# A change to a kernel

A Trainium2 kernel in raw Bass for eight cores. Each change is traced through the code before it is run; then its result is given, and at the end why.

## The inputs

From the reference program:

~~~python
D_MODEL = 1024
BATCH = 1
SEQ = 1024
DEPTH = 1
CHUNK = 64
PLE_DIM = 256
EPS = 1e-6
A_HEADS = 8
A_HEAD_DIM = 64
A_WIDTH = A_HEADS * A_HEAD_DIM
A_LOOKBACK = 8
A_BAND = A_LOOKBACK + 1
REL_CLIP = 128
N_REL = 2 * REL_CLIP + 1
B_HEADS = 4
B_KEY_DIM = 128
B_VAL_DIM = 128
B_QK_WIDTH = B_HEADS * B_KEY_DIM
B_V_WIDTH = B_HEADS * B_VAL_DIM
CONV_WIDTH = 4
B_CONV_CH = 2 * B_QK_WIDTH + B_V_WIDTH
D_FF = ((8 * D_MODEL // 3 + 255) // 256) * 256
N_BRANCH = 2
SPLIT_A = 3 * A_WIDTH
SPLIT_CONV = SPLIT_A + B_CONV_CH
SPLIT_Z = SPLIT_CONV + B_V_WIDTH
SPLIT_BETA = SPLIT_Z + B_HEADS
SPLIT_DECAY = SPLIT_BETA + B_HEADS
D_IN = SPLIT_DECAY + N_BRANCH * D_MODEL
kernel_name = "hybrid_chunked_attn_gated_deltanet_block"
_drawn_inputs = setup_inputs
def setup_inputs(seed: int = 0) -> dict:
    key = jax.random.key(seed)
    ks = jax.random.split(key, 24)
    f32 = jnp.float32
    def nrm(k, shape, scale):
        return jax.random.normal(k, shape, f32) * scale
    def gain(k, shape):
        return 1.0 + 0.1 * jax.random.normal(k, shape, f32)
    x = jax.random.normal(ks[0], (BATCH, SEQ, D_MODEL), f32)
    p = jax.random.normal(ks[1], (DEPTH, BATCH, SEQ, PLE_DIM), f32)
    g_mix = gain(ks[2], (DEPTH, D_MODEL))
    w_in = nrm(ks[3], (DEPTH, D_MODEL, D_IN), D_MODEL ** -0.5)
    conv_w = nrm(ks[4], (DEPTH, CONV_WIDTH, B_CONV_CH), CONV_WIDTH ** -0.5)
    a_log = jnp.log(jax.random.uniform(ks[5], (DEPTH, B_HEADS), f32, 1.0, 16.0))
    dt = jnp.exp(jax.random.uniform(ks[6], (DEPTH, B_HEADS), f32,
                                    np.log(1e-3), np.log(1e-1)))
    dt_bias = dt + jnp.log(-jnp.expm1(-dt))
    rel_bias = nrm(ks[7], (DEPTH, A_HEADS, N_REL), 0.1)
    w_onorm = gain(ks[8], (DEPTH, B_VAL_DIM))
    w_branch_a = nrm(ks[9], (DEPTH, A_WIDTH, D_MODEL), A_WIDTH ** -0.5)
    w_branch_b = nrm(ks[10], (DEPTH, B_V_WIDTH, D_MODEL), B_V_WIDTH ** -0.5)
    w_out = nrm(ks[11], (DEPTH, D_MODEL, D_MODEL), D_MODEL ** -0.5)
    g_ffn = gain(ks[12], (DEPTH, D_MODEL))
    w_gate_up = nrm(ks[13], (DEPTH, D_MODEL, 2 * D_FF), D_MODEL ** -0.5)
    w_down = nrm(ks[14], (DEPTH, D_FF, D_MODEL), D_FF ** -0.5)
    g_ple = gain(ks[15], (DEPTH, D_MODEL))
    w_ple_gate = nrm(ks[16], (DEPTH, D_MODEL, D_MODEL), D_MODEL ** -0.5)
    w_ple_proj = nrm(ks[17], (DEPTH, PLE_DIM, D_MODEL), PLE_DIM ** -0.5)
    g_final = gain(ks[18], (D_MODEL,))
    return {"x": x, "p": p, "g_mix": g_mix, "w_in": w_in, "conv_w": conv_w,
            "a_log": a_log, "dt_bias": dt_bias, "rel_bias": rel_bias, "w_onorm": w_onorm,
            "w_branch_a": w_branch_a, "w_branch_b": w_branch_b, "w_out": w_out,
            "g_ffn": g_ffn, "w_gate_up": w_gate_up, "w_down": w_down,
            "g_ple": g_ple, "w_ple_gate": w_ple_gate, "w_ple_proj": w_ple_proj,
            "g_final": g_final}
def setup_inputs(seed=0):
    import zlib
    import numpy as np
    out = dict(_drawn_inputs(seed))
    spreads = {}
    factors = {'rel_bias': 8.0, 'g_ple': 3.601}
    for name, (base, spread) in spreads.items():
        noise = np.random.default_rng([zlib.crc32(name.encode()), seed]).standard_normal(out[name].shape)
        drawn = base * np.exp(spread * noise) if base else spread * noise
        out[name] = __import__('jax').numpy.asarray(drawn.astype(out[name].dtype))
    for name, factor in factors.items():
        out[name] = (out[name] * factor).astype(out[name].dtype)
    return out
~~~

## The kernel

This version passes the check below. Parts that the changes do not touch are left out, as marked.

~~~python
import numpy as np
import concourse.bass as bass
from concourse import mybir
from contextlib import ExitStack
CORES, P, D = 8, 128, 1024
S = 1024
KT = D // P
HALF = KT // 2
TILES = S // P
OWN = S - P
A_HEADS, A_DIM, LOOKBACK, REL_CLIP, CHUNK = 8, 64, 8, 128, 64
PAIRS = A_HEADS // 2
WINDOW = 5 * P
OLD = S - WINDOW
HALFW = WINDOW // 2
VALUE_TILES = WINDOW // P
BANK = 512
# ... lines 18 to 36 left out
THIRDS = ((0, OLD), (OLD, OLD + HALFW), (OLD + HALFW, S))
class Job:
    def __init__(self, kind, pieces, tokens=None, feature=None):
        self.kind, self.pieces, self.tokens, self.feature = kind, pieces, tokens, feature
        self.width = BANK if tokens is None else tokens[1] - tokens[0]
OWN_ORDER = (("conv_q", 0), ("key", 0), ("conv_q", 1), ("key", 1), ("query", 0), ("conv_q", 2), ("key", 2), ("query", 1),
             ("conv_q", 3), ("key", 3), ("query", 2), ("query", 3))
def early_jobs():
# ... lines 45 to 57 left out
    for kind, f in OWN_ORDER:
        if kind == "conv_q":
            held(kind, FEATS + f, ((S - Q_COLS, S),))
        else:
            held(kind, f, THIRDS[1:] if kind == "key" else ((OWN, S),))
# ... lines 63 to 109 left out
for _name, _i in _order:
    _b = job_of(_name).pieces[_i][0]
    _ends_block, _ends_job = _last_use[_b] == (_name, _i), _i == len(job_of(_name).pieces) - 1
    if _ends_block or _ends_job:
        _count += 1
        MARKED.add((_name, _i))
# ... lines 116 to 149 left out
    last = before(w_slot, n)[0]
# ... lines 151 to 170 left out
ATTENTION_SLOTS = A_HEADS + 2
# ... lines 172 to 195 left out
LAST_THIRD = {JOBS[j].feature: n for n, j in enumerate(CONV_JOBS) if JOBS[j].tokens[1] == S}
CONV_FEATURES = [JOBS[j].feature for j, job in enumerate(JOBS)
                 if job.kind == "conv_q" or job.kind == "conv" and job.tokens[1] == S]
# ... lines 199 to 214 left out
def stages():
# ... lines 216 to 269 left out
    last = c0 + 3 * (TILES - 1)
# ... lines 271 to 273 left out
    for n, step in enumerate((c0 + 10, c0 + 16, last + 3, ATTENTION0 - 1)):
        put(step, "bias", n)
# ... lines 276 to 309 left out
def hybrid_block(nc, x_t, x_own, p_t, blocks, consts_d, params_d, gains_d, bias_d, out_d, gc_rows):
    f32, f32r = mybir.dt.float32, mybir.dt.float32r
    ALU, ACT, AX = mybir.AluOpType, mybir.ActivationFunctionType, mybir.AxisListType
    ctx = ExitStack()
    with ctx:
# ... lines 315 to 319 left out
        h_new = at("h_new", [P, 2, KT, WINDOW], f32r, 24 * K)
        x_sb = at("x_sb", [P, KT, S], f32, 64 * K)
        sq = [at(f"sq{k}", [P, S], f32, (96 + 4 * k) * K) for k in range(KT)]
        SQUARES_BY_DVE = (2, 5)
        SQUARE_SUMS = ((0, 1, 2), (2, 3, 3), (0, 2, 3), (4, 5, 4), (6, 7, 6))
        bd_rows = at("bd_rows", [16, S], f32, 144 * K)
# ... lines 326 to 328 left out
        rstd = at("rstd", [P, S], f32, 160 * K)
        kvb = at("kvb", [P, TILES, FEATS, P], f32, 64 * K)
        convin = [at(f"convin{n}", [P, PAD + S], f32, 96 * K + 4128 * n) for n in range(2)]
        cq = at("cq", [P, Q_COLS], f32, 100.5 * K)
        va_tok = at("va_tok", [P, 5, PAIRS * P], f32, 104 * K)
        ka = at("ka", [P, PAIRS, WINDOW], f32, 8 * K)
        qa = at("qa", [P, PAIRS, P], f32, 18 * K)
# ... lines 336 to 354 left out
        bias = at("bias", [P, A_HEADS, WINDOW], f32, 128 * K)
        gate_sb = at("gate_sb", [P, 2 * D], f32, 148 * K)
        z_sb = at("z_sb", [P, BANK], f32, 156 * K)
        z_unit = at("z_unit", [P, BANK], f32, 158 * K)
        sc = [at(f"sc{n}", [P, WINDOW], f32, 96 * K + 2560 * n) for n in range(2)]
        pr = [at("pr0", [P, WINDOW], f32, 101 * K), at("pr1", [P, WINDOW], f32, 118 * K)]
        prT = [at("prT0", [P, WINDOW], f32, 118 * K + 2560), at("prT1", [P, WINDOW], f32, 114 * K)]
        y_tok = [at(f"y_tok{n}", [P, BANK], f32, (124 + 2 * n) * K) for n in range(2)]
# ... lines 363 to 365 left out
        prod = [at(f"prod{n}", [P, BANK], f32, (96 + 2 * n) * K) for n in range(2)]
# ... lines 367 to 372 left out
        sig = [at(f"sig{n}", [P, BANK], f32, (144 + 2 * n) * K) for n in range(2)]
# ... lines 374 to 389 left out
        nmax, row_sum, r_sum = tiny("nmax", 2), tiny("row_sum", 4), tiny("r_sum", 2)
# ... lines 391 to 399 left out
        def w_part(n, a):
# ... lines 401 to 403 left out
            if s < EARLY_W + MID_W:
                s -= EARLY_W
                return h_new[:, a, 2 * s:2 * s + 2, 0:BANK]
            if s == OLD_W:
                return w_old[a][:, :]
            return w_late[s - EARLY_W - MID_W][a][:, :]
        def w_columns(n, a, part):
            w = w_part(n, a)
            return w[:, part, :] if EARLY_W <= w_slot(n) < EARLY_W + MID_W else w[:, part * BANK:(part + 1) * BANK]
        def raw_block(n):
            r = raw[raw_slot(n)][:, :]
            return r.rearrange("p (k n) -> p k n", k=2) if EARLY_W <= w_slot(n) < EARLY_W + MID_W else r
        ident = consts[:, C_IDENT:C_IDENT + P]
        ones = consts[:, C_ONES:C_ONES + P]
        cum = consts[:, C_CUM:C_CUM + P]
        decay_mask = consts[:, C_MASK:C_MASK + P]
        onorm = consts[:, C_ONORM:C_ONORM + P]
        fold = consts[0:16, C_FOLD:C_FOLD + 8]
        eps_col = params[:, P_EPS:P_EPS + 1]
        acc2 = ctx.enter_context(nc.psum_tensor("acc2", [P, 2 * BANK], f32))
        pair_a = ctx.enter_context(nc.psum_tensor("pair_a", [P, 2 * BANK], f32))
        one2 = ctx.enter_context(nc.psum_tensor("one2", [P, 2 * BANK], f32))
        pair_b = ctx.enter_context(nc.psum_tensor("pair_b", [P, 2 * BANK], f32))
# ... lines 427 to 432 stand in the diff
            return bank.rearrange("p (m i) -> p m i", i=n)
        tok_ps, kk_ps = by_head(one2[:, :]), by_head(pair_b[:, :])
        turn_ps, state_ps = by_head(one[0]), by_head(one[1])
        kq_ps, q_ps = by_head(pair_b[:, 0:BANK]), by_head(pair_b[:, BANK:2 * BANK])
        n32_ps = [blocks_of(pair_a[:, n * BANK:n * BANK + BANK // 2], SUB) for n in range(2)]
        u32_ps = [blocks_of(pair_a[:, n * BANK + BANK // 2:(n + 1) * BANK], SUB) for n in range(2)]
        n64_ps = u64_ps = blocks_of(pair_b[:, 0:BANK], 64)
        def sem(name):
            return ctx.enter_context(nc.semaphore(name))
        def sems(names):
            return [sem(n) for n in names.split()]
        params_loaded, consts_loaded, own_loaded, p_loaded, out_stored = sems(
            "params_loaded consts_loaded own_loaded p_loaded out_stored")
        x_loaded = [sem(f"x_loaded{k}") for k in range(KT)]
        raw_loaded = [sem(f"raw_loaded{s}") for s in range(RAW + len(MORE_AT) + len(ONCE_AT))]
        mask_loaded = [sem(f"mask_loaded{s}") for s in range(2)]
        gain_loaded = [sem(f"gain_loaded{n}") for n in range(3)]
        gcb_loaded = [sem(f"gcb_loaded{s}") for s in range(2)]
        bias_loaded = [sem(f"bias_loaded{n}") for n in range(A_HEADS // 2)]
        gc_stored = sem("gc_stored")
        hi_made, lo_made, multiplied, emptied_dve, emptied_act = sems(
            "hi_made lo_made multiplied emptied_dve emptied_act")
        h_hi_made, h_lo_made, sq_act, sq_added, sum_ready, rstd_made, rows_made, cols_ready, cols_read = sems(
            "h_hi_made h_lo_made sq_act sq_added sum_ready rstd_made rows_made cols_ready cols_read")
        wg_zeroed, wg_hi, wg_made, g8_ready = sems("wg_zeroed wg_hi wg_made g8_ready")
        rate_made, decay_in, decay_ln, g_made, gc_ready, gc_read, gct_ready, gct_made, gc_done, gdiff_made = sems(
            "rate_made decay_in decay_ln g_made gc_ready gc_read gct_ready gct_made gc_done gdiff_made")
        tap_made, conv_made, silu_made = sems("tap_made conv_made silu_made")
        tok_ready, kk_ready, squares_made, ss_made, r_made, cb_made, dec_made, kdec_made, aT_made, diag_made, ck_made = sems(
            "tok_ready kk_ready squares_made ss_made r_made cb_made dec_made kdec_made aT_made diag_made ck_made")
        tt_made, inv_made, spread_made, spread_pool, t64_made, n32_ready, ns32_made, u32_ready, t32_made, n64_ready, ns64_made, u64_ready, tt_final = sems(
            "tt_made inv_made spread_made spread_pool t64_made n32_ready ns32_made u32_ready t32_made n64_ready ns64_made u64_ready tt_final")
        v_ready, vtok_made, ks_ready, R_made, tr_ready, w_made, ds_ready, kept_made, state_made = sems(
            "v_ready vtok_made ks_ready R_made tr_ready w_made ds_ready kept_made state_made")
        kq_ready, q_made, pT_made, qs_ready, oq_made, gamq_made, o_made, o_inv_made, o_normed, yb_made = sems(
            "kq_ready q_made pT_made qs_ready oq_made gamq_made o_made o_inv_made o_normed yb_made")
        sc_ready, sc_read, max_made, pr_made, prT_ready, prT_made, oa_ready, ya_made = sems(
            "sc_ready sc_read max_made pr_made prT_ready prT_made oa_ready ya_made")
        yT_ready, yT_hi, yT_lo, merged_made, mT_ready, mT_hi, mT_lo = sems(
            "yT_ready yT_hi yT_lo merged_made mT_ready mT_hi mT_lo")
        x_made, x_sq, xg_made, hT_ready, hT_hi, hT_lo, rstdx_made = sems(
            "x_made x_sq xg_made hT_ready hT_hi hT_lo rstdx_made")
        sil_made, hid_made, hidT_ready, hidT_hi, hidT_lo, p_hi, p_lo, sig_made, out_act, out_dve, merge_read, gate_made, z_made, quarter_ready = sems(
            "sil_made hid_made hidT_ready hidT_hi hidT_lo p_hi p_lo sig_made out_act out_dve merge_read gate_made z_made quarter_ready")
        def lo_wait(eng, n):
            eng.wait_ge(lo_made, n + 1)
        def make_hi(act, n):
            act.wait_ge(raw_loaded[raw_slot(n)], 16 * (RAW_BEFORE[n][1] + 1))
            if W_BEFORE[n] is not None:
                act.wait_ge(multiplied, mark_before(n))
            nc.scalar.activation(w_part(n, 0), raw_block(n), ACT.Copy).then_inc(hi_made, 1)
        def make_lo(dve, n):
            dve.wait_ge(hi_made, n + 1)
            nc.vector.tensor_tensor(w_part(n, 1), raw_block(n), w_part(n, 0).bitcast(f32), ALU.subtract).then_inc(lo_made, 1)
        class Ahead:
            def __init__(self, make):
                self.make, self.next = make, 0
# ... lines 490 to 503 left out
        def tile_of(t):
            return slice(t * P, (t + 1) * P)
        def window(tokens):
            return slice(tokens[0] - OLD, tokens[1] - OLD)
        def half_of(c):
            return slice(c * BANK, (c + 1) * BANK)
# ... lines 510 to 515 left out
        def mats(r):
            return slice(ROUND * r, ROUND * (r + 1))
        def quarter(n):
            return slice(SUB * n, SUB * (n + 1))
        def tap(f, w):
            return params[:, P_CONV + CONV * f + w:P_CONV + CONV * f + w + 1]
        def moved(buf, s):
            return buf[:, PAD - s:PAD - s + S].rearrange("p (t i) -> p t i", i=P)
        LOWER, UPPER = slice(0, 64), slice(64, P)
        block = ctx.enter_context(nc.Block())
        @block.sync
        def _(sp):
# ... lines 528 to 533 left out
            for n in RAW_ORDER:
                last = RAW_BEFORE[n][0]
                if n in MORE_AT:
# ... lines 537 to 539 left out
                    else:
                        sp.wait_ge(sc_read, (4, 4, 5, A_HEADS, A_HEADS)[s])
# ... lines 542 to 562 left out
        def _(pool):
# ... lines 564 to 567 left out
            def add_gc(h):
                src = gc_rows.rearrange("(t h) i -> h t i", h=B_HEADS)[h].unsqueeze(0).to_broadcast([P, TILES, P])
                pool.wait_ge(mask_loaded[h % 2], 16 * (h // 2 + 1))
                pool.dma_start(gcb[h % 2][:, :, :], src, accum_op=ALU.add).then_inc(gcb_loaded[h % 2], 16)
# ... lines 572 to 608 left out
        def _(act):
# ... lines 610 to 630 left out
            for k in range(KT):
# ... lines 632 to 634 left out
                A(h_new[:, 0, k, :], x_sb[:, k, OLD:S], ACT.Copy, scale=gain).then_inc(h_hi_made, 1)
# ... lines 636 to 639 left out
            A(rstd[:, :], pair_b[:, :], ACT.Ln, bias=eps_col, scale=1.0 / D)
# ... lines 641 to 663 left out
            for step in range(ATTENTION0):
# ... lines 665 to 667 left out
                for name, n in STAGES[step]:
# ... lines 669 to 678 left out
                    if name == "decay":
# ... lines 680 to 685 left out
                        A(lb[:, :], sp_a[:, :], ACT.Ln, bias=1.0)
                        A(sp_b[:, :], sp_b[:, :], ACT.Ln, bias=1.0).then_inc(decay_ln, 1)
                    if name == "cum":
                        log_exp()
                        act.wait_ge(gc_ready, 1)
                        A(gc_sb[:, :], one[1][:, 0:MATS], ACT.Copy).then_inc(gc_read, 1)
                        A(neg_gc[:, :], one[1][:, 0:MATS], ACT.Copy, scale=-1.0)
                        A(gam[:, :], one[1][:, 0:MATS], ACT.Exp).then_inc(gc_read, 1)
                        A(g_end[:, :], one[1][:, MATS:2 * MATS], ACT.Exp).then_inc(gc_read, 1)
                    if name == "gc":
                        act.wait_ge(gct_ready, 1)
                        A(gc_t[:, :], pair_b[0:MATS, 0:P], ACT.Copy).then_inc(gct_made, 1)
# ... lines 698 to 705 left out
                    if name == "norm":
                        log_exp()
                        act.wait_ge(ss_made, n + 1)
                        A(of_head(ln_ss, n), of_head(ss, n), ACT.Ln, bias=eps_col)
# ... lines 710 to 712 left out
                    if name == "prep":
# ... lines 714 to 717 left out
                        A(dec7[:, n, :], gcb[n % 2][:, own, :], ACT.Exp, bias=col(neg_gc, own, n))
                        for t in range(TILES):
                            last = A(gcb[n % 2][:, t, :], gcb[n % 2][:, t, :], ACT.Exp, bias=col(c_b, t, n))
# ... lines 721 to 745 left out
                    if name == "n64":
                        act.wait_ge(n64_ready, n + 1)
                        A(Ns64[UPPER, :, :], n64_ps[UPPER, :, :], ACT.Copy).then_inc(ns64_made, 1)
                    if name == "u64":
                        act.wait_ge(u64_ready, n + 1)
                        A(aT_all[LOWER, mats(n), UPPER], u64_ps[LOWER, :, :], ACT.Copy).then_inc(tt_final, 1)
# ... lines 752 to 761 left out
                    if name == "kq":
# ... lines 763 to 766 left out
                        A(ln_q[:, :], ssq[:, :], ACT.Ln, bias=eps_col)
# ... lines 768 to 775 left out
                    if name == "bias":
                        act.wait_ge(tr_ready, (3, 5, TILES, TILES)[n])
                        if n == A_HEADS // 2 - 1:
                            act.wait_ge(ds_ready, TILES - 1)
                        two = slice(2 * n, 2 * n + 2)
                        act.dma_start(bias[:, two, :], bias_d[:, two, :]).then_inc(bias_loaded[n], 16)
                    if name == "osum":
                        act.wait_ge(o_made, 1)
                        log_exp()
                        square_sums(o_sb, oq, sso)
                        A(ln_o[:, :], sso[:, :], ACT.Ln, bias=eps_col, scale=1.0 / B_DIM)
# ... lines 787 to 796 left out
            for u in range(ATTENTION_SLOTS):
                if u < A_HEADS:
                    act.wait_ge(max_made, u + 1)
                    if u >= 2:
                        act.wait_ge(prT_ready, u - 1)
                    A(pr[u % 2][:, :], sc[u % 2][:, :], ACT.Exp, bias=nmax[:, u % 2:u % 2 + 1],
                      accum_out=row_sum[:, u % 4:u % 4 + 1]).then_inc(pr_made, 1)
                if u == A_HEADS - 1:
                    act.wait_ge(yT_ready, 1)
                    A(yT[1][0][:, :, :], by_head(pair_a[:, half_of(1)]), ACT.Copy).then_inc(yT_hi, 1)
                if 1 <= u <= A_HEADS:
                    act.wait_ge(prT_ready, u)
                    if u >= 3:
                        act.wait_ge(oa_ready, u - 2)
                    A(prT[1 - u % 2][:, :], pair_b[:, 0:WINDOW], ACT.Copy).then_inc(prT_made, 1)
                if u == 2:
                    A(z_unit[:, :], z_unit[:, :], ACT.Ln, bias=1.0)
# ... lines 814 to 822 left out
            act.wait_ge(sc_read, A_HEADS)
# ... lines 824 to 826 left out
            act.wait_ge(prT_ready, A_HEADS)
# ... lines 828 to 834 left out
            A(yT[0][0][:, :, :], by_head(pair_a[:, half_of(0)]), ACT.Copy).then_inc(yT_hi, 1)
# ... lines 836 to 839 left out
            round_half(mT[0], 0, pair_b[:, half_of(0)], mT_ready, 1, mT_hi)
            ahead.to(makeable(last_block(("branch_a", 0))))
            round_half(mT[0], 1, pair_b[:, half_of(1)], mT_ready, 2, mT_hi)
# ... lines 843 to 845 left out
            def squares(n, c):
# ... lines 847 to 850 left out
                if c == 0:
                    A(ss_eps[:, n:n + 1], ssx[:, 2 * n:2 * n + 1], ACT.Identity, bias=eps_col, scale=1.0 / D)
                    act.drain()
            def own_rstd(n):
                A(ln_x[:, n:n + 1], ssx[:, 2 * n + 1:2 * n + 2], ACT.Ln, bias=ss_eps[:, n:n + 1], scale=1.0 / D)
# ... lines 856 to 858 left out
            round_half(hT[0], 0, pair_a[:, half_of(0)], hT_ready, 1, hT_hi)
            squares(0, 0)
            ahead.to(makeable(last_block(("out", 0))))
            round_half(hT[0], 1, pair_a[:, half_of(1)], hT_ready, 2, hT_hi)
# ... lines 863 to 868 left out
            for i in range(GROUPS + 1):
# ... lines 870 to 875 left out
                if i >= 1:
# ... lines 877 to 880 left out
                    A(hidT[v % 2][0][:, :, :], one[v % 2][:, 0:GROUP].rearrange("p (k n) -> p k n", k=2), ACT.Copy
# ... lines 882 to 885 left out
            round_half(hT[0], 0, one[0][:, :], hT_ready, 3, hT_hi)
            ahead.to(last_block(("ple", 1), HALF))
            round_half(hT[0], 1, one[1][:, :], hT_ready, 4, hT_hi)
# ... lines 889 to 895 left out
            def quarter_of(q):
                return slice(BANK + q * GROUP, BANK + (q + 1) * GROUP)
# ... lines 898 to 904 left out
            A(ss_eps[:, 2:3], ssx[:, 4:5], ACT.Identity, bias=eps_col, scale=1.0 / D)
            job_done(act, ("ple", 1))
            A(sig[1][:, GROUP:], one[0][:, 0:GROUP], ACT.Sigmoid, scale=rstd_x[:, 1:2]).then_inc(sig_made, 1)
# ... lines 908 to 910 left out
            A(ss_eps[:, 3:4], ssx[:, 5:6], ACT.Identity, bias=ss_eps[:, 2:3], scale=1.0 / D)
# ... lines 912 to 916 left out
            A(ln_x[:, 2:3], ssx[:, 6:7], ACT.Ln, bias=ss_eps[:, 3:4], scale=1.0 / D)
# ... lines 918 to 923 left out
        def _(dve):
            V = nc.vector
            TTs, STT, TS = V.tensor_tensor, V.scalar_tensor_tensor, V.tensor_scalar
# ... lines 927 to 933 left out
            def add_squares(n):
# ... lines 935 to 937 left out
                TTs(sq[a][:, :], sq[a][:, :], sq[b][:, :], ALU.add).then_inc(sq_added, 1)
            ahead.to(0)
            for k in range(KT):
                gain = params[:, P_GMIX + k:P_GMIX + k + 1]
                dve.wait_ge(h_hi_made, 2 * k + 1)
                STT(h_old[1][:, k, :], x_sb[:, k, 0:OLD], gain, h_old[0][:, k, :].bitcast(f32), ALU.mult, ALU.subtract
                    ).then_inc(h_lo_made, 1)
                dve.wait_ge(h_hi_made, 2 * k + 2)
                STT(h_new[:, 1, k, :], x_sb[:, k, OLD:S], gain, h_new[:, 0, k, :].bitcast(f32), ALU.mult, ALU.subtract
# ... lines 947 to 952 left out
            def taps(buf, f):
# ... lines 954 to 956 left out
                for s in range(1, CONV):
                    if s > 1:
                        dve.drain()
                    last = STT(dst, moved(buf, s), tap(f, CONV - 1 - s), dst, ALU.mult, ALU.add)
                return last
            def taps_of_query(dst, src, f):
                dve.drain()
                last = TS(dst, src[:, Q_COLS - P:], tap(f, CONV - 1), None, ALU.mult)
                for s in range(1, CONV):
                    dve.drain()
                    last = STT(dst, src[:, Q_COLS - P - s:Q_COLS - s], tap(f, CONV - 1 - s), dst, ALU.mult, ALU.add)
                return last
            def empty(j):
# ... lines 970 to 975 left out
                elif job.kind == "key":
                    TTs(ka[:, f, window(job.tokens)], src, norm, ALU.mult).then_inc(emptied_dve, 1)
                else:
# ... lines 979 to 983 left out
                    else:
                        dst = qa[:, f, :]
                    V.tensor_copy(dst, more)
                    dve.drain()
                    TTs(dst, src, dst, ALU.add).then_inc(emptied_dve, 1)
                    if job.kind == "query":
                        dve.drain()
                        TTs(dst, dst, norm, ALU.mult)
            def finish_query(j):
                f = JOBS[j].feature
                dve.drain()
                TTs(cq[:, :], cq[:, :], rstd[:, S - Q_COLS:S], ALU.mult)
                taps_of_query(qb[:, f - FEATS, :], cq[:, :], f).then_inc(conv_made, 1)
            dve.wait_ge(rstd_made, 1)
            for buf in convin:
                V.memset(buf[:, 0:PAD], 0.0)
            empty(0)
            dve.wait_ge(g8_ready, 1)
            TTs(bd_rows[:, :], one2[0:16, :], rstd[0:16, :], ALU.mult).then_inc(rows_made, 1)
# ... lines 1003 to 1013 stand in the diff
            raw_d = gates8[:, :].rearrange("p (t c) -> p t c", c=8)[:, :, 4:8]
            g4 = g_log[:, :].rearrange("p (t c) -> p t c", c=4)
            b4 = beta[:, :].rearrange("p (t c) -> p t c", c=4)
            for step in range(ATTENTION0):
                if step < RECURSION0:
                    ahead.to(weights_by(step - 1))
                for name, n in STAGES[step]:
                    if name == "decay":
                        dve.wait_ge(cols_ready, 1)
                        V.tensor_copy(gates8[:, :], one[0][:, 0:64])
                        V.tensor_copy(rstd_tok[:, :], one[0][:, 64:104])
                        TS(neg_own[:, :], one[0][:, 96:104], -1.0, None, ALU.mult).then_inc(cols_read, 1)
                        dve.drain()
                        bias4 = params[:, P_DTB:P_DTB + 4].unsqueeze(1).to_broadcast([P, TILES, 4])
                        TTs(raw_d, raw_d, bias4, ALU.add)
                        dve.drain()
                        TS(g4, raw_d, 0.0, None, ALU.max)
                        TS(b4, raw_d, -1.0, None, ALU.mult)
# ... lines 1032 to 1035 left out
                    if name == "rates":
                        dve.wait_ge(decay_ln, 1)
                        TS(beta[:, :], sp_a[:, :], 1.0, None, ALU.add)
                        TTs(g_log[:, :], g_log[:, :], sp_b[:, :], ALU.add)
# ... lines 1040 to 1043 left out
                        STT(g4, g4, -1.0, per_head, ALU.mult, ALU.mult).then_inc(g_made, 1)
                    if name == "ends":
                        dve.wait_ge(gc_read, 3)
                        TTs(gdiff[:, :], one[1][:, MATS:2 * MATS], gc_sb[:, :], ALU.subtract).then_inc(gdiff_made, 1)
                        TS(ngam[:, :], gam[:, :], -1.0, None, ALU.mult)
                        dve.drain()
                        STT(lb[:, :], gc_sb[:, :], -1.0, lb[:, :], ALU.mult, ALU.subtract)
                    if name == "ss":
                        dve.wait_ge(squares_made, n + 1)
                        V.tensor_reduce(of_head(ss, n), squared[:, :, :], AX.X, ALU.add).then_inc(ss_made, 1)
# ... lines 1054 to 1087 left out
                    if name == "ks":
# ... lines 1089 to 1091 left out
                        for h in range(B_HEADS):
                            last = STT(R[:, h, :], state_ps[:, h, :], col(ngam, n, h), kvb[:, n, h, :],
                                       ALU.mult, ALU.add)
# ... lines 1095 to 1098 left out
                    if name == "ds":
# ... lines 1100 to 1103 left out
                        elif n < TILES - 1:
                            dve.wait_ge(kept_made, n)
                            TTs(state[:, :, :], kept[:, :, :], state_ps, ALU.add).then_inc(state_made, 1)
                    if name == "pq":
                        dve.wait_ge(q_made, 1)
                        TS(rq[:, :], rq[:, :], B_DIM ** -0.5, None, ALU.mult)
                        for h in range(B_HEADS):
                            last = STT(pT[:, h, :], kq_ps[:, h, :], col(rk, TILES - 1, h), dec7[:, h, :],
# ... lines 1112 to 1115 left out
                    if name == "osum":
                        dve.wait_ge(oq_made, 1)
                        for h in range(B_HEADS):
                            last = STT(o_sb[:, h, :], state_ps[:, h, :], rq[:, h:h + 1], oq[:, h, :], ALU.mult, ALU.add)
                        last.then_inc(o_made, 1)
                    if name == "onorm":
                        dve.wait_ge(o_inv_made, 1)
                        for h in range(B_HEADS):
                            last = STT(o_sb[:, h, :], o_sb[:, h, :], ro[:, h:h + 1], onorm, ALU.mult, ALU.mult)
# ... lines 1125 to 1128 left out
                    if JOBS[j].kind == "conv_q":
                        finish_query(j)
                ahead.to(weights_by(step - 1))
                for j in ENDED[step]:
                    if not EMPTIED_BY_ACT[j]:
                        empty(j)
            def gated_b(c):
                job_done(dve, ("branch_b", c))
                dve.wait_ge(gate_made, c + 1)
                TTs(prod[c][:, :], acc[c][:, :], gate_sb[:, half_of(2 + c)], ALU.mult).then_inc(merge_read, 1)
            for u in range(ATTENTION_SLOTS):
                if u + 1 < A_HEADS:
                    biased(u + 1)
                if u == ATTENTION_SLOTS - 1:
                    gated_b(0)
                if u >= 2:
                    v = u - 2
# ... lines 1146 to 1152 stand in the diff
                    TTs(z_sb[:, :], z_sb[:, :], z_unit[:, :], ALU.mult)
                    dve.drain()
                    TTs(y_tok[1][:, :], o_sb[:, :, :].rearrange("p h n -> p (h n)"), z_sb[:, :], ALU.mult
                        ).then_inc(yb_made, 1)
                if u == A_HEADS - 1:
                    dve.wait_ge(yT_hi, 1)
                    TTs(yT[1][1][:, :, :], by_head(pair_a[:, half_of(1)]), yT[1][0][:, :, :].bitcast(f32), ALU.subtract
                        ).then_inc(yT_lo, 1)
                if u < ATTENTION_SLOTS - 1:
                    ahead.to(weights_by(ATTENTION0 + u - 1))
            def lo_half(dst, c, src, rounded, count, made):
                dve.wait_ge(rounded, count)
                TTs(dst[1][:, 4 * c:4 * c + 4, :], by_head(src), dst[0][:, 4 * c:4 * c + 4, :].bitcast(f32),
                    ALU.subtract).then_inc(made, 1)
            ahead.to(FIRST_LATE - 2)
            dve.wait_ge(yT_hi, 2)
            TTs(yT[0][1][:, :, :], by_head(pair_a[:, half_of(0)]), yT[0][0][:, :, :].bitcast(f32), ALU.subtract
# ... lines 1170 to 1172 left out
            for c in range(2):
                job_done(dve, ("branch_a", c))
                dve.wait_ge(gate_made, 3 + c)
                TTs(gate_sb[:, half_of(c)], one[c][:, :], gate_sb[:, half_of(c)], ALU.mult)
                dve.drain()
                TTs(merged[:, half_of(c)], prod[c][:, :], gate_sb[:, half_of(c)], ALU.add).then_inc(merged_made, 1)
                if c == 1:
                    ahead.to(last_block(("out", 1), HALF))
                lo_half(mT, c, pair_b[:, half_of(c)], mT_hi, c + 1, mT_lo)
            def residual(c, src, gain):
                TTs(x_res[:, half_of(c)], x_res[:, half_of(c)], src, ALU.add).then_inc(x_made, 1)
# ... lines 1184 to 1190 left out
            for c in range(2):
                job_done(dve, ("out", c))
                residual(c, acc[c][:, :], 0)
                if c == 0:
                    ahead.to(makeable(last_block(("out", 0), HALF)))
                    lo_half(hT, 0, pair_a[:, half_of(0)], hT_hi, 1, hT_lo)
            ahead.to(makeable(last_block(("out", 1), HALF)))
            lo_half(hT, 1, pair_a[:, half_of(1)], hT_hi, 2, hT_lo)
# ... lines 1199 to 1202 left out
            for i in range(GROUPS + 1):
                if i < GROUPS:
# ... lines 1205 to 1208 left out
                    STT(hid[i % 2][:, :], acc[i % 2][:, GROUP:2 * GROUP], rstd_x[:, 0:1], sil[i % 2][:, :],
                        ALU.mult, ALU.mult).then_inc(hid_made, 1)
                if i >= 1:
                    v = i - 1
                    dve.wait_ge(hidT_hi, v + 1)
                    TTs(hidT[v % 2][1][:, :, :], one[v % 2][:, 0:GROUP].rearrange("p (k n) -> p k n", k=2),
# ... lines 1215 to 1220 left out
            residual(0, pair_b[:, half_of(0)], 1)
            ahead.to(last_block(("proj", 1)))
            job_done(dve, ("down", GROUPS - 1, 1))
            residual(1, pair_b[:, half_of(1)], 1)
            lo_half(hT, 0, one[0][:, :], hT_hi, 3, hT_lo)
            ahead.to(last_block(("ple", 1), HALF))
            lo_half(hT, 1, one[1][:, :], hT_hi, 4, hT_lo)
            ahead.to(N_BLOCKS)
            def add_gated(cols_of, gate, made):
                dve.wait_ge(sig_made, made)
                job_done(dve, ("proj", 0 if made == 1 else 1))
                TTs(gate, gate, pair_a[:, cols_of], ALU.mult)
                dve.drain()
                TTs(x_res[:, cols_of], x_res[:, cols_of], gate, ALU.add).then_inc(x_made, 1)
# ... lines 1235 to 1238 left out
            for q in range(2):
                cols_of = slice(BANK + q * GROUP, BANK + (q + 1) * GROUP)
# ... lines 1241 to 1245 left out
            TS(out_sb[:, half_of(1)], xg[:, half_of(1)], rstd_x[:, 2:3], None, ALU.mult).then_inc(out_dve, 1)
        @block.tensor
        def _(pe):
            mm, tr = nc.tensor.matmul, nc.tensor.transpose
# ... lines 1250 to 1254 left out
            def piece(j, i, passes=PASSES):
# ... lines 1256 to 1265 left out
                if job.tokens is None:
                    own = tile_of(job.feature if job.kind == "value" else VALUE_TILES - 1)
                    for a, b in PASSES:
                        last = mm(bank_of(j), h_new[:, a, k, own], w_columns(n, b, part),
                                  start=(first and a + b == 0), stop=(end and a == 1))
                elif job.kind in ("conv_q", "query"):
                    w = [w_part(n, a)[:, part * P:(part + 1) * P] for a in range(2)]
                    both = bank_of(j)[:, :2 * job.width].rearrange("p (a n) -> p a n", a=2)
                    if not first:
                        mm(both[:, 0, :], w[1], h_new[:, 0, k, window(job.tokens)], start=False, stop=False)
                    last = mm(both, w[0], h_new[:, :, k, window(job.tokens)], start=first, stop=end)
                    if first:
                        last = mm(both[:, 0, :], w[1], h_new[:, 0, k, window(job.tokens)], start=False, stop=False)
                else:
                    for a, b in passes:
                        h = h_old[b][:, k, :] if job.tokens[0] < OLD else h_new[:, b, k, window(job.tokens)]
                        last = mm(bank_of(j)[:, :job.width], w_part(n, a)[:, part * P:(part + 1) * P], h,
                                  start=(first and a + b == 0), stop=(end and a == 1))
                marked(last, j, i)
            def gates(k, a):
                first, end = k + a == 0, k == KT - 1 and a == 1
                mm(one2[:, 0:OLD], wg[:, k, :], h_old[a][:, k, :], start=first, stop=False)
                mm(one2[:, OLD:BANK], wg[:, k, :], h_new[:, a, k, 0:BANK - OLD], start=False, stop=end)
                return mm(one2[:, BANK:S], wg[:, k, :], h_new[:, a, k, BANK - OLD:], start=first, stop=end)
            for k in range(KT):
                for j in range(FIRST_JOBS):
# ... lines 1292 to 1296 left out
                    mm(bank_of(j)[:, :JOBS[j].width], w, h, start=(k == 0), stop=False)
                if k == 0:
                    pe.wait_ge(wg_made, 1)
                gates(k, 0)
                pe.wait_ge(h_lo_made, 2 * k + 2)
                for j in range(FIRST_JOBS):
                    piece(j, k, FIRST_LO)
                last = gates(k, 1)
            last.then_inc(g8_ready, 1)
            for half in range(2):
                for n, k in ((3, 0), (4, 4), (5, 6)):
                    pe.wait_ge(sq_added, n)
                    last = mm(pair_b[:, half_of(half)], first_ones[:, :], sq[k][:, half_of(half)], start=(k == 0), stop=(k == 6))
            last.then_inc(sum_ready, 1)
            def heads(out, left, right, ready):
                for h in range(B_HEADS):
                    last = mm(out[:, h, :], left(h), right(h), start=True, stop=True)
                last.then_inc(ready, 1)
# ... lines 1315 to 1329 stand in the diff
                    if name == "cols":
                        pe.wait_ge(consts_loaded, 16)
                        pe.wait_ge(rows_made, 1)
                        for t in range(TILES):
                            mm(one[0][:, t * 8:(t + 1) * 8], bd_rows[:, tile_of(t)], fold, start=True, stop=True)
                        for t in range(5):
                            last = tr(one[0][:, 64 + 8 * t:72 + 8 * t], rstd[0:8, tile_of(TILES - 5 + t)], ident[0:8, 0:8])
                        last.then_inc(cols_ready, 1)
                    if name == "cum":
                        pe.wait_ge(g_made, 1)
                        mm(one[1][:, 0:MATS], cum, g_log[:, :], start=True, stop=True)
                        mm(one[1][:, MATS:2 * MATS], ones, g_log[:, :], start=True, stop=True).then_inc(gc_ready, 1)
                    if name == "gc":
                        pe.wait_ge(gc_read, 1)
                        tr(pair_b[0:MATS, 0:P], gc_sb[:, :], ident).then_inc(gct_ready, 1)
                    if name == "tok":
                        pe.wait_ge(silu_made, n + 1)
                        if n:
# ... lines 1348 to 1355 left out
                    if name == "kk":
# ... lines 1357 to 1360 left out
                        for t in range(TILES):
                            k_t = kvb[:, t, B_HEADS + n, :]
                            last = mm(kk_ps[:, t, :], k_t, k_t, start=True, stop=True)
                        last.then_inc(kk_ready, 1)
                    if name == "n32":
# ... lines 1366 to 1370 left out
                        for m in range(ROUND):
                            for half in range(2):
                                a, b = quarter(2 * half), quarter(2 * half + 1)
                                last = mm(n32_ps[half][b, m, :], aT_all[a, ROUND * n + m, b], Tc[a, ROUND * n + m, :],
                                          start=True, stop=True)
                        last.then_inc(n32_ready, 1)
                    if name == "u32":
                        pe.wait_ge(spread_pool if n else spread_made, max(n, 1))
                        pe.wait_ge(ns32_made, n + 1)
                        for m in range(ROUND):
                            for half in range(2):
                                a, b = quarter(2 * half), quarter(2 * half + 1)
                                inv_t = aT_all[b, ROUND * n + m, b]
                                last = mm(u32_ps[half][a, m, :], Ns32[b, m, :], inv_t, start=True, stop=True)
                                if half == 0:
                                    mm(u32_ps[half][b, m, :], inv_t, Ns32[b, m, :], start=True, stop=True)
                        last.then_inc(u32_ready, 1)
                    if name == "n64":
# ... lines 1389 to 1394 left out
                        for m in range(ROUND):
                            last = mm(n64_ps[UPPER, m, :], aT_all[LOWER, ROUND * n + m, UPPER], T64[n % 2][:, m, :],
                                      start=True, stop=True)
                        last.then_inc(n64_ready, 1)
                    if name == "u64":
# ... lines 1400 to 1402 left out
                        for m in range(ROUND):
                            last = mm(u64_ps[LOWER, m, :], Ns64[UPPER, m, :], aT_all[UPPER, ROUND * n + m, UPPER],
# ... lines 1405 to 1434 left out
                    if name == "kq":
                        pe.wait_ge(silu_made, len(CONV_FEATURES))
                        pe.wait_ge(tt_final, ROUNDS)
                        for h in range(B_HEADS):
                            mm(kq_ps[:, h, :], key(TILES - 1)(h), qb[:, h, :], start=True, stop=True)
# ... lines 1440 to 1445 left out
                    if name == "score":
                        scores(0)
                for j, i in PIECES[step]:
                    piece(j, i)
            def stream(name, x, out, start=0, end=None, begins=True, ends=True):
                pieces = LATE[name].pieces
                for i in range(len(pieces))[start:end]:
                    n, part, k = pieces[i]
                    if i == start or pieces[i - 1][0] != n:
                        lo_wait(pe, n)
                    for a, b in PASSES:
                        last = mm(out, x[a][:, k, :], w_columns(n, b, part), start=(begins and i == 0 and a + b == 0),
                                  stop=(ends and i == len(pieces) - 1 and a == 1))
                    marked(last, name, i)
            def turn_half(out, src, ready):
                for n in range(4):
                    last = tr(out[:, tile_of(n)], src[:, tile_of(n)], ident)
                last.then_inc(ready, 1)
            for u in range(ATTENTION_SLOTS):
                if u == A_HEADS - 1:
                    pe.wait_ge(yb_made, 1)
                    pe.wait_ge(sc_read, A_HEADS)
# ... lines 1468 to 1475 stand in the diff
                    stream(("branch_b", 0), yT[1], acc[0][:, :])
                if 1 <= u <= A_HEADS:
                    pe.wait_ge(pr_made, u)
                    if u == 1:
                        pe.wait_ge(oq_made, 1)
                    else:
                        pe.wait_ge(prT_made, u - 1)
                    for n in range(5):
                        last = tr(pair_b[:, tile_of(n)], pr[1 - u % 2][:, tile_of(n)], ident)
                    last.then_inc(prT_ready, 1)
                if u >= 2:
                    v = u - 2
                    pe.wait_ge(prT_made, v + 1)
                    if v == 0:
                        pe.wait_ge(o_made, 1)
# ... lines 1491 to 1497 stand in the diff
            pe.wait_ge(ya_made, A_HEADS)
            turn_half(pair_a[:, half_of(0)], y_tok[0], yT_ready)
            stream(("branch_b", 1), yT[1], acc[1][:, :], 2)
            pe.wait_ge(yT_lo, 2)
            stream(("branch_a", 0), yT[0], one[0][:, :])
            stream(("branch_a", 1), yT[0], one[1][:, :], 0, 2)
            pe.wait_ge(merged_made, 1)
            turn_half(pair_b[:, half_of(0)], merged[:, half_of(0)], mT_ready)
            stream(("branch_a", 1), yT[0], one[1][:, :], 2)
            pe.wait_ge(merge_read, 2)
            pe.wait_ge(mT_lo, 1)
            for c in range(2):
                stream(("out", c), mT, acc[c][:, :], 0, HALF)
                if c == 0:
                    pe.wait_ge(merged_made, 2)
                    turn_half(pair_b[:, half_of(1)], merged[:, half_of(1)], mT_ready)
# ... lines 1514 to 1517 left out
            turn_half(pair_a[:, half_of(0)], xg[:, half_of(0)], hT_ready)
# ... lines 1519 to 1522 left out
            turn_half(pair_a[:, half_of(1)], xg[:, half_of(1)], hT_ready)
# ... lines 1524 to 1527 left out
            def turn_hidden(v):
# ... lines 1529 to 1531 left out
                for n in range(2):
                    last = tr(one[v % 2][:, tile_of(n)], hid[v % 2][:, tile_of(n)], ident)
                last.then_inc(hidT_ready, 1)
            turn_hidden(0)
            for i in range(2, GROUPS):
# ... lines 1537 to 1541 left out
                for c in range(2):
                    stream(("down", v, c), hidT[v % 2], pair_b[:, half_of(c)], begins=v == 0, ends=False)
            turn_hidden(GROUPS - 1)
            pe.wait_ge(p_lo, 1)
            stream(("proj", 0), pT_ple, pair_a[:, half_of(0)])
            for c in range(2):
                for v in (GROUPS - 2, GROUPS - 1):
                    pe.wait_ge(hidT_lo, v + 1)
                    stream(("down", v, c), hidT[v % 2], pair_b[:, half_of(c)], begins=False, ends=v == GROUPS - 1)
            pe.wait_ge(xg_made, 3)
            turn_half(one[0], xg[:, half_of(0)], hT_ready)
            stream(("proj", 1), pT_ple, pair_a[:, half_of(1)])
            pe.wait_ge(xg_made, 4)
            turn_half(one[1], xg[:, half_of(1)], hT_ready)
            pieces = LATE[("ple", 1)].pieces
            quarters = [acc[1][:, 0:GROUP], one[0][:, 0:GROUP]]
            def ple_quarter(q, start, end):
                for i in range(start, end):
# ... lines 1560 to 1563 left out
                    for a, b in PASSES:
                        last = mm(quarters[q], hT[a][:, k, :], w[b], start=(i == 0 and a + b == 0),
# ... lines 1566 to 1589 left out
def streamed(w):
    k, n = w.shape[0] // (2 * P), w.shape[1] // BANK
    return w.reshape(k, 2, P, n, BANK).transpose(3, 0, 2, 1, 4).reshape(n, k, P, 2 * BANK)
def kernel(**inputs):
# ... lines 1594 to 1598 left out
    aw, qkv = A_HEADS * A_DIM, B_HEADS * B_DIM
    qa, ka = (held(w_in[:, aw * n:aw * (n + 1)]) for n in range(2))
# ... lines 1601 to 1610 left out
    parts = [kb, vb, va[0], *({"conv_q": qb, "key": ka, "query": qa}[kind][n:n + 1] for kind, n in OWN_ORDER), z, gates]
# ... lines 1612 to 1615 left out
    blocks = np.concatenate([x.reshape(-1, P, 2 * BANK) for x in parts]).astype(f, copy=False)
# ... lines 1617 to 1629 left out
    qi, kj = np.arange(P)[:, None], np.arange(WINDOW)[None, :]
    idx = np.clip(WINDOW - P + qi - kj, -REL_CLIP, REL_CLIP) + REL_CLIP
# ... lines 1632 to 1636 left out
    for c in range(CORES):
        own = slice(c * P, (c + 1) * P)
        tokens = np.zeros((S, D), f)
        tokens[OWN - c * P:] = x[:(c + 1) * P]
        valid = band & (kj >= WINDOW - (c + 1) * P)
        maps.append({
            "x_t": np.ascontiguousarray(tokens.T).reshape(KT, P, S), "x_own": np.ascontiguousarray(x[own]),
            "p_t": np.ascontiguousarray(p[own].T.reshape(2, P, P).transpose(1, 0, 2)), "blocks": blocks,
            "consts": consts, "params": params, "gains": gains,
            "bias": np.where(valid[:, None, :], table, f(NEG)).astype(f, copy=False)})
# ... lines 1647 to 1652 left out
    return np.concatenate([r.results[c]["out"] for c in range(CORES)]).reshape(1, S, D)
~~~

## The check

Each version is built for the chip and then run in the instruction-level simulator with its race detector on. The run must end, and the outputs must be finite and agree with the reference within bounds. A version can fail by a data race, a semaphore race, a deadlock, NaN or inf, wrong values, a read of memory that it has not written, or a refusal by the build. The simulator fills memory that was never written with NaN and refuses most reads of bytes that still belong to an earlier tile. The race detector takes semaphore waits and drains, with what follows from them, as order. Queue order serves between TensorE's matmuls and transposes, except in the row-tile case below; on another engine it does not order a compute instruction's write after an earlier compute instruction's read, whatever the distance. It also counts as data races, when nothing orders them, two engines on one PSUM bank and 32-partition quadrant, reads included; two matmuls from different row tiles of one tiling mode into one bank and quadrant; and two Pool instructions in which different Q7 cores both read or both write the same 16 partitions, the cores being counted from each operand's start partition. A wait on an engine's compute instruction covers its earlier compute instructions. Most reads of SBUF or PSUM bytes last written under another tensor's name are refused, padding included.

## Change 1, to the kernel above

~~~diff
--- before.py
+++ after.py
@@ -427,6 +427,7 @@
         acc = [acc2[:, n * BANK:(n + 1) * BANK] for n in range(2)]
         one = [one2[:, n * BANK:(n + 1) * BANK] for n in range(2)]
         banks = [*acc, pair_a[:, 0:BANK], pair_a[:, BANK:2 * BANK], *one, pair_b[:, BANK:2 * BANK]]
+        oa_ps = [pair_b[:, S - (n + 1) * A_DIM:S - n * A_DIM] for n in range(2)]
         def by_head(bank):
             return bank.rearrange("p (h i) -> p h i", i=P)
         def blocks_of(bank, n):
@@ -1003,11 +1004,11 @@
             for j in range(1, FIRST_JOBS):
                 empty(j)
             def biased(h):
-                dve.wait_ge(sc_ready, h + 1)
+                dve.wait_ge(sc_ready, h // 2 + 1)
                 dve.wait_ge(bias_loaded[h // 2], 16)
                 if h >= 2:
                     dve.wait_ge(pr_made, h - 1)
-                STT(sc[h % 2][:, :], pair_a[:, 0:WINDOW], A_DIM ** -0.5, bias[:, h, :], ALU.mult, ALU.add
+                STT(sc[h % 2][:, :], (pair_a, one2)[h % 2][:, 0:WINDOW], A_DIM ** -0.5, bias[:, h, :], ALU.mult, ALU.add
                     ).then_inc(sc_read, 1)
                 dve.drain()
                 V.tensor_reduce(nmax[:, h % 2:h % 2 + 1], sc[h % 2][:, :], AX.X, ALU.max, negate=True).then_inc(max_made, 1)
@@ -1146,7 +1147,7 @@
                     dve.wait_ge(oa_ready, v + 1)
                     V.reciprocal(r_sum[:, u % 2:u % 2 + 1], row_sum[:, v % 4:v % 4 + 1])
                     dve.drain()
-                    TS(y_tok[0][:, v * A_DIM:(v + 1) * A_DIM], one[u % 2][:, 0:A_DIM], r_sum[:, u % 2:u % 2 + 1], None,
+                    TS(y_tok[0][:, v * A_DIM:(v + 1) * A_DIM], oa_ps[u % 2], r_sum[:, u % 2:u % 2 + 1], None,
                        ALU.mult).then_inc(ya_made, 1)
                 if u == 4:
                     dve.wait_ge(z_made, 1)
@@ -1315,15 +1316,17 @@
             def key(t):
                 return lambda h: kvb[:, t, B_HEADS + h, :]
             last_query = max(j for j, job in enumerate(JOBS) if job.kind == "query")
-            def scores(h):
-                if h == 0:
+            def scores(p):
+                if p == 0:
                     emptied(pe, last_query)
                     pe.wait_ge(tt_final, ROUNDS)
+                    pe.wait_ge(o_made, 1)
                 else:
-                    pe.wait_ge(sc_read, h)
-                rows = slice(A_DIM * (h % 2), A_DIM * (h % 2 + 1))
-                for a, e in ((0, BANK), (BANK, WINDOW)):
-                    last = mm(pair_a[:, a:e], qa[rows, h // 2, :], ka[rows, h // 2, a:e], start=True, stop=True)
+                    pe.wait_ge(sc_read, 2 * p)
+                for n in range(WINDOW // P):
+                    for out, rows in ((pair_a, LOWER), (one2, UPPER)):
+                        last = mm(out[:, tile_of(n)], qa[rows, p, :], ka[rows, p, tile_of(n)],
+                                  start=True, stop=True)
                 last.then_inc(sc_ready, 1)
             for step in range(ATTENTION0):
                 for place, (name, n) in enumerate(STAGES[step]):
@@ -1468,8 +1471,8 @@
                     turn_half(pair_a[:, half_of(1)], y_tok[1], yT_ready)
                 for j, i in PIECES[ATTENTION0 + u]:
                     piece(j, i)
-                if u + 1 < A_HEADS:
-                    scores(u + 1)
+                if u % 2 and u + 1 < A_HEADS:
+                    scores((u + 1) // 2)
                 if u == A_HEADS + 1:
                     pe.wait_ge(yT_lo, 1)
                     emptied(pe, len(JOBS) - 1)
@@ -1491,7 +1494,7 @@
                     if v >= 2:
                         pe.wait_ge(ya_made, v - 1)
                     for n in range(5):
-                        last = mm(one[v % 2][:, 0:A_DIM], prT[v % 2][:, tile_of(n)],
+                        last = mm(oa_ps[v % 2], prT[v % 2][:, tile_of(n)],
                                   va_tok[:, n, v * A_DIM:(v + 1) * A_DIM], start=(n == 0), stop=(n == 4))
                     last.then_inc(oa_ready, 1)
             stream(("branch_b", 1), yT[1], acc[1][:, :], 0, 2)
~~~

### Trace

1. The hunks in order.
   - Hunk 1 adds `oa_ps`: `pair_b[:, 960:1024]` for n=0 and `pair_b[:, 896:960]` for n=1.
   - Hunk 2 makes `biased(h)` wait for `sc_ready >= h // 2 + 1` and read `pair_a` for even h and `one2` for odd h, columns 0:640.
   - Hunk 3 makes the y_tok scaling read `oa_ps[u % 2]` instead of `one[u % 2][:, 0:A_DIM]`.
   - Hunk 4 makes `scores(p)` do two heads, with LOWER rows into `pair_a` and UPPER rows into `one2`, in five 128-column pieces. It adds a wait on `o_made` at p=0 and a wait on `sc_read >= 2p` later, with one increment of `sc_ready` per pair.
   - Hunk 5 calls `scores((u + 1) // 2)` at u = 1, 3, 5.
   - Hunk 6 moves the attention output matmuls into `oa_ps[v % 2]`.

2. Shapes and row tiles of the new scores. Each matmul has K=64, M=128 and N=128. `tile_of(n)` for n=0..3 lies in the first bank of its tensor and n=4 (512:640) in the second, so no output crosses a bank. LOWER starts at partition 0 and UPPER at 64 for both operands. Could the two row tiles meet in one bank? LOWER always goes to `pair_a` and UPPER always to `one2`, which are different banks. Each piece is its own start/stop group, and start clears bits, not data, so earlier pieces keep their values. This closes.

3. Counts of `sc_ready` and `sc_read`.
   - `scores(0)` gives `sc_ready` = 1. `biased(0)` and `biased(1)` both need 1, and leave `sc_read` at 2.
   - At PE u=1, `scores(1)` waits for 2, which `biased(1)` in DVE slot 0 supplies. It makes `sc_ready` = 2, and `biased(2)` and `biased(3)` need 2.
   - At u=3, `scores(2)` waits for 4. `biased(3)` runs in DVE slot 2 and needs `pr_made >= 2`, which comes from ACT slot 1.
   - At u=5, `scores(3)` waits for 6. `biased(5)` runs in DVE slot 4, after DVE slot 3 has waited for `oa_ready >= 2`, which PE slot 3 produces.
   - The last reader, `biased(7)`, needs `7 // 2 + 1` = 4, the final count. PE at u=7 waits for `sc_read >= 8`, which `biased(7)` in DVE slot 6 supplies.

   No cycle appears in the loop, and neither `pair_a` nor `one2` is rewritten before the pair's two readers finish.

4. The wait on `o_made` in `scores(0)`. `o_made` comes from the DVE "osum" stage, which waits for `oq_made` and reads `state_ps`, a view of `one[1]`. The wait protects that read from the new write into `one2`. Could it deadlock? It would if PE reached "score" before the matmuls that feed "osum". The lines that place these stages are left out, so this stays undecided.

5. Contents of `pair_b` during attention. Its two banks are 0:512 and 512:1024.
   - PE transposes in slot u: `last = tr(pair_b[:, tile_of(n)], pr[1 - u % 2][:, tile_of(n)], ident)` for n=0..4, covering 0:640. The fifth one, 512:640, is in the second bank.
   - ACT reads `pair_b[:, 0:WINDOW]`, also 0:640, and so reads both banks.
   - `oa_ps` at 896:1024 lies in the second bank, on all 128 partitions.

   The bytes are disjoint. The bank and all four quadrants are shared by PE, ACT and DVE. The Trainium skill's PSUM page says that two engines on one bank and quadrant collide even at disjoint columns, reads included. The question is whether waits separate them.

6. PE output matmul against the ACT copy, at u=2.
   - PE waits for `pr_made >= 2` and `prT_made >= 1`, transposes head 1 and makes `prT_ready` = 2. Then, with v=0, it waits for `prT_made >= 1` (already met) and `o_made >= 1`, and writes `oa_ps[0]` = 960:1024.
   - ACT in slot 2 does its Exp, waits for `prT_ready >= 2`, and copies `pair_b[:, 0:640]` into `prT[1]`. The `oa_ready` wait exists only for u >= 3. That copy makes `prT_made` = 2.

   Does PE wait for `prT_made >= 2` before the output matmul? It does not: `pe.wait_ge(prT_made, v + 1)` is 1 here. Does ACT wait for these matmuls? Not at u=2. ACT's read and PE's write are unordered in the second bank.

7. The same pair in a middle trip, u=5. PE transposes head 4 and makes `prT_ready` = 5. Then v=3: it waits for `prT_made >= 4` and `ya_made >= 2` and writes `oa_ps[1]`. ACT in slot 5 waits for `prT_ready >= 5` and `oa_ready >= 3`, the latter being the end of v=2's matmuls, not v=3's. Its read makes `prT_made` = 5, which PE has not waited for. `ya_made >= 2` comes from DVE work on head 1 and implies nothing about this copy. Again there is no order. At u=8, v=6 waits for `prT_made >= 7` while ACT makes 8, so it is the same there. At u=9 PE does no transpose and waits for `prT_made >= 8`, so that trip alone is ordered against ACT.

8. DVE read against the others. DVE slot 2 (v=0) waits for `oa_ready >= 1` and reads `oa_ps[0]`, making `ya_made` = 1. PE slot 3 transposes head 2 into 0:640 after `pr_made >= 3` and `prT_made >= 2`. Does `pr_made` = 3 imply that DVE read? It needs `max_made >= 3`, from `biased(2)` in DVE slot 1, which precedes the slot 2 read. `prT_made` = 2 does not depend on it either. The `ya_made` wait applies only for v >= 2. PE's transpose write into the second bank is therefore unordered with DVE's read of it. ACT slot 3's copy waits for `oa_ready >= 1`, the same event that releases DVE, so those two reads are unordered as well. Previously the output sat in `one[v % 2]`, outside `pair_b`, so these pairs did not share a bank.

9. Values and accumulation. The fp32 transposes in the second bank may clear its bits, but the five output matmuls of a head are issued consecutively on PE, with no transpose between them, and MATMULs keep program order. The partial sum is intact. The indices agree: `u % 2` equals `v % 2` for v = u-2. Reuse of `oa_ps[v % 2]` is guarded by `ya_made >= v - 1`. DVE takes one PSUM tensor input in each changed instruction, which is legal.

10. Weighing. The score pairing and its counts hold on the printed lines. The move of the attention outputs into the second bank of `pair_b` leaves PE writes, ACT reads and DVE reads of one bank and quadrant with no wait between them, first at u=2 (step 6). This is independent of timing in the order graph. The only rival is a deadlock through the added `o_made` wait, which the printed lines do not establish. The forecast is a data race reported as a PSUM bank conflict.

Verdict before the run: it fails with a data race (chance of passing: 3 in 100).

### Result

The version failed with a data race.

~~~text
PsumBankConflict: PSUM bank conflict (core 0): Activation READ(pair_b) and the earlier PE WRITE(pair_b) both use PSUM bank 7, partitions 0-31, and nothing orders them: the earlier instruction is PE instruction #1632 and engine Activation is only synchronized with PE instructions through #1627.
Prior Instruction I-4525 :  PE Matmult out=[dt.float32@pair_b_set+960:[[1024, 128], [1, 64]]] in=[dt.float32@va_tok_70_set+2048:[[2560, 128], [1, 64]], dt.float32@prT0_104_set+512:[[640, 128], [1, 128]]] start_tensor_calc=False stop_tensor_calc=True tile_size=(128, 128) tile_position=(0, 0)  update:S[oa_ready]++1
Current Instruction I-1092 : ACT Activation wait:S[prT_ready]>=2 out=[dt.float32@prT1_105_set:[[640, 128], [1, 640]]] in=[dt.float32@pair_b_set:[[1024, 128], [1, 640]], 0, 1, 0] func=ActivationFunctionType.Copy  update:S[prT_made]++1
~~~

## Trying a fix

Steps 6 to 8 found it. PE's write at `pair_b+960` is step 6's u=2 write to `oa_ps[0]`; ACT's copy with `prT_ready>=2` is its unordered partner in bank 7, synchronized only through PE #1627, not #1632. The repair must also close step 8's pair.

~~~diff
--- before.py
+++ after.py
@@ -1484,4 +1484,6 @@
                     else:
                         pe.wait_ge(prT_made, u - 1)
+                    if u >= 3:
+                        pe.wait_ge(ya_made, u - 2)
                     for n in range(5):
                         last = tr(pair_b[:, tile_of(n)], pr[1 - u % 2][:, tile_of(n)], ident)
@@ -1489,5 +1491,5 @@
                 if u >= 2:
                     v = u - 2
-                    pe.wait_ge(prT_made, v + 1)
+                    pe.wait_ge(prT_made, min(u, A_HEADS))
                     if v == 0:
                         pe.wait_ge(o_made, 1)
~~~

Each slot now orders transposes, ACT copy, output matmuls, DVE read, next transposes, so every pair of engines in bank 7 is separated. The counts are reachable: ACT's copy u needs `prT_ready` u and, of `oa_ready`, only u-2, and `ya_made` u-2 comes from DVE slot u-1. PE having reached the u=2 output also shows that the `o_made` wait passed. The remaining risks are a cycle through left-out weight work and a later conflict that this one hid. Chance of passing: 85 in 100.

The patched version failed with a data race.

~~~text
PsumBankConflict: PSUM bank conflict (core 0): DVE READ(pair_b) and the earlier PE WRITE(pair_b) both use PSUM bank 7, partitions 0-31, and nothing orders them: the earlier instruction is PE instruction #1765 and engine DVE is only synchronized with PE instructions through #1749. Two engines may not access one 2048-byte PSUM bank within the same 32-partition quadrant at the same time, reads included and whether or not their bytes overlap (here partitions 0-127 on PE and 0-127 on DVE): the bank is one single-ported RAM per partition and the hardware does not arbitrate. On trn2 the NEFF runs to completion and NRT reports TRAINIUM_NC_ERROR_TYPE_PSUM_COLLISION (NRT_EXEC_COMPLETED_WITH_ERR, code 1004), a colliding read can return corrupted data and a colliding Activation or DVE write is mostly dropped; measured for every pairing of a PE write, an Activation read or write and a DVE read or write in one block, clean across quadrants and across banks. Order the two with a semaphore wait, or put them on different banks. (neuron-cc's scheduler fences such pairs, in a pass concourse does not ru
~~~

### A second try, on top of the first

The first fault is gone, but the patch fell short at the last slot. Its `ya_made` wait stands in the transpose branch, which `1 <= u <= A_HEADS` skips at u=9. There PE writes v=7 after `ya_made >= v - 1`, that is 6. DVE slot 8 reads v=6 from bank 7 after `oa_ready >= 7`. That read makes `ya_made` 7, which PE never awaits. Counted from the first message, where waits took no number, PE #1749 is likely v=6's last matmul. Twelve `branch_b` matmuls then put #1765 among v=7's five. The message is cut after its explanation. Moving the output from `one[v % 2]` into one shared bank made the old two-slot reuse wait too weak. The output matmuls themselves must wait for `ya_made >= v`, because this place covers every slot.

~~~diff
--- before.py
+++ after.py
@@ -1494,6 +1494,6 @@
                     if v == 0:
                         pe.wait_ge(o_made, 1)
-                    if v >= 2:
-                        pe.wait_ge(ya_made, v - 1)
+                    if v >= 1:
+                        pe.wait_ge(ya_made, v)
                     for n in range(5):
                         last = mm(oa_ps[v % 2], prT[v % 2][:, tile_of(n)],
~~~

At u=9 PE now waits for count 7, given by DVE slot 8 before slot 9's `gated_b(0)`, so no cycle appears. In slots 3 to 8 the wait equals the one already before the transposes. Head 7's read is followed by `ya_made >= A_HEADS` before PE uses `pair_b` again. The run got as far as this late write, which leaves mainly a later conflict in left-out lines as the risk. Chance of passing: 90 in 100.

The patched version passed the check.

The last two versions differ only in the wait on `ya_made` before the output matmuls. On the printed lines it adds order only at u=9, so the pass bears out the fault there. The two waits of the first try were run only together, and the patched version was not run on a chip. It cures the fault, giving up the overlap of transposes with DVE's scaling and of output matmuls with ACT's copy. "Each slot now orders" was false at u=9. "PE never awaits" is false: `pe.wait_ge(ya_made, A_HEADS)` follows the loop. The twelve `branch_b` matmuls were guessed from left-out lines.

## Why change 1 failed

The deciding rule is on the Trainium skill's PSUM page: two engines may not touch one bank and quadrant without order, even at disjoint columns. Before the change, `one[v % 2]` kept the output out of `pair_b` and put consecutive heads in different banks.

The second fault has the same rule. A wait that protects the reuse of one buffer does not separate DVE's read of one half of `oa_ps` from PE's write of the other half in the same bank.

By that page a chip would be harmed if the accesses overlap: `PSUM_COLLISION`, status 1004, and mostly wrong data for the reader. Not run.

The trace in hindsight. Step 6 decided it, down to the slot, the head and the missing wait. The doubt left open in step 4, a deadlock through `pe.wait_ge(o_made, 1)` in `scores(0)`, rested on left-out lines. The result settles it: PE reached its head 0 output matmuls, which come after `scores(0)`, and the patched version keeps the same wait. Step 8's further pairs follow from the printed waits, though the first message does not name them. Step 9's `ya_made >= v - 1` guards only the reused columns. The trace did not pair DVE's read of one head with PE's output matmuls for the next, and those are what remained at u=9 after the first try.

To carry over. When a PSUM result is moved into unused columns of another tensor, list every engine's access to that whole bank and quadrant, and find an order, by a wait or a chain of waits, between each pair on two different engines, reads included, not only between accesses that share columns.
